# A change to a kernel

A Trainium2 kernel in raw Bass for eight cores. Each change is traced through the code before it is run; then its result is given, and at the end why.

## The inputs

From the reference program:

~~~python
D_MODEL = 1024
BATCH = 1
SEQ = 1024
DEPTH = 1
CONV_CH = D_MODEL
CONV_WIDTH = 31
HEAD_DIM = 128
HEADS_PER_GROUP = 4
ATTN_GROUPS = ((128, 1), (512, 4), (2048, 16))
N_GROUPS = len(ATTN_GROUPS)
N_ATTN_HEADS = HEADS_PER_GROUP * N_GROUPS
ATTN_WIDTH = N_ATTN_HEADS * HEAD_DIM
ATTN_OUT_WIDTH = HEADS_PER_GROUP * HEAD_DIM
BLOCK = 128
D_FF = 2816
EPS = 1e-6
IN_WIDTH = 2 * CONV_CH + 3 * ATTN_WIDTH + 2 * D_MODEL
kernel_name = "hybrid_conformer_dilated_attn_block"
_drawn_inputs = setup_inputs
def setup_inputs(seed: int = 0) -> dict:
    key = jax.random.key(seed)
    ks = jax.random.split(key, 24)
    def w(k, shape, fan_in):
        return jax.random.normal(k, shape, jnp.float32) * (fan_in ** -0.5)
    def gain(k, shape):
        return 1.0 + 0.02 * jax.random.normal(k, shape, jnp.float32)
    def small(k, shape):
        return 0.02 * jax.random.normal(k, shape, jnp.float32)
    Lr = DEPTH
    return {
        "x": jax.random.normal(ks[0], (BATCH, SEQ, D_MODEL), jnp.float32),
        "ffn1_norm": gain(ks[1], (Lr, D_MODEL)),
        "ffn1_w_gate": w(ks[2], (Lr, D_MODEL, D_FF), D_MODEL),
        "ffn1_w_up": w(ks[3], (Lr, D_MODEL, D_FF), D_MODEL),
        "ffn1_w_down": w(ks[4], (Lr, D_FF, D_MODEL), D_FF),
        "mix_norm": gain(ks[5], (Lr, D_MODEL)),
        "w_in": w(ks[6], (Lr, D_MODEL, IN_WIDTH), D_MODEL),
        "conv_dw_kernel": w(ks[7], (Lr, CONV_WIDTH, CONV_CH), CONV_WIDTH),
        "conv_dw_bias": small(ks[8], (Lr, CONV_CH)),
        "conv_ln_gain": gain(ks[9], (Lr, CONV_CH)),
        "conv_ln_bias": small(ks[10], (Lr, CONV_CH)),
        "conv_w_out": w(ks[11], (Lr, CONV_CH, D_MODEL), CONV_CH),
        "attn_w_out": w(ks[12], (Lr, ATTN_OUT_WIDTH, D_MODEL), ATTN_OUT_WIDTH),
        "w_o": w(ks[13], (Lr, D_MODEL, D_MODEL), D_MODEL),
        "ffn2_norm": gain(ks[14], (Lr, D_MODEL)),
        "ffn2_w_gate": w(ks[15], (Lr, D_MODEL, D_FF), D_MODEL),
        "ffn2_w_up": w(ks[16], (Lr, D_MODEL, D_FF), D_MODEL),
        "ffn2_w_down": w(ks[17], (Lr, D_FF, D_MODEL), D_FF),
        "final_norm": gain(ks[18], (D_MODEL,)),
    }
def setup_inputs(seed=0):
    import zlib
    import numpy as np
    out = dict(_drawn_inputs(seed))
    spreads = {}
    factors = {'ffn1_norm': 6.014,
     'mix_norm': 6.257,
     'conv_dw_bias': 34.26,
     'conv_ln_gain': 172.755,
     'conv_ln_bias': 177.68,
     'ffn2_norm': 28.902,
     'final_norm': 24.284}
    for name, (base, spread) in spreads.items():
        noise = np.random.default_rng([zlib.crc32(name.encode()), seed]).standard_normal(out[name].shape)
        drawn = base * np.exp(spread * noise) if base else spread * noise
        out[name] = __import__('jax').numpy.asarray(drawn.astype(out[name].dtype))
    for name, factor in factors.items():
        out[name] = (out[name] * factor).astype(out[name].dtype)
    return out
~~~

## The kernel

This version passes the check below. Parts that the changes do not touch are left out, as marked.

~~~python
from contextlib import ExitStack
import numpy as np
import concourse.bass as bass
from concourse import mybir
F32 = mybir.dt.float32
F32R = mybir.dt.float32r
ALU = mybir.AluOpType
ACT = mybir.ActivationFunctionType
AXX = mybir.AxisListType.X
CORES = 8
P = 128
SEQ = 1024
D_MODEL = 1024
KT = D_MODEL // P
D_FF = 2816
FT = D_FF // P
TAPS = 31
# ... lines 18 to 26 left out
TOKENS = 704
PART = TOKENS // 2
# ... lines 29 to 41 left out
FIRST_TILE = tuple(sum(CHUNKS[:c]) for c in range(len(CHUNKS)))
GRANULE = 512
# ... lines 44 to 49 left out
    for _i in range(_n):
# ... lines 51 to 57 left out
    for _ in range(2):
# ... lines 59 to 61 left out
N_LOADS = len(LOADS)
LANDED = []
for _d, (_, _w) in enumerate(LOADS):
# ... lines 65 to 67 left out
for _d, (_g, _w) in enumerate(LOADS):
# ... lines 69 to 72 left out
    while _first < _w:
# ... lines 74 to 76 left out
        F_OPS.append((_d, _at + _first, _g + _first, _n, _wide))
# ... lines 78 to 90 left out
S_Q = [_take(4) for _ in range(GROUPS)]
for _g in (2, 1, 0):
    S_K[_g] = _take(4)
for _g in (1, 0):
    S_V[_g] = tuple(_take(1) for _ in range(4))
# ... lines 96 to 100 left out
for _n in range(len(FF2) + 1):
    if _n < len(FF2):
        S_UP2.append(_take(KT if FF2[_n] == 512 else KT // 2))
    if _n >= 1:
        S_DOWN2.append(_take(FF2[_n - 1] // P))
N_SLABS = _next
N_DMAS = N_SLABS // 2
SLAB = 1024
# ... lines 109 to 115 left out
for _d in range(N_DMAS):
# ... lines 117 to 120 left out
    _free.append(_slot)
    _before = [_e for _e in range(_d) if SLOT[_e] == _slot]
    SLOT.append(_slot)
    LAST_IN_SLOT.append(_before[-1] if _before else None)
    LOAD_NUMBER.append(len(_before) + 1)
# ... lines 126 to 144 stand in the diff
        BANK_USES.append(BANK_USES[-8])
    B_DOWN.append(len(BANK_USES))
    for _j in range(KT):
        BANK_USES += [("down", KT * _c + _j)] * 2
BANK_FROM = len(BANK_USES) % 8
N_DOWN1 = KT * len(CHUNKS)
# ... lines 151 to 157 stand in the diff
        def sem(name):
            return ctx.enter_context(nc.semaphore(name))
# ... lines 160 to 166 stand in the diff
        slopes = alloc("slopes", [P, N_SLOPES])
        eps = alloc("eps", [P, 1])
        scores_odd = alloc("scores_odd", [P, KEYS])
        rstd = scores_odd[:, 0:TOKENS]
# ... lines 171 to 177 left out
        row_rstd = alloc("row_rstd", [P, 2])
        with ExitStack() as model:
            h_hi = alloc("h_hi", [P, KT, TOKENS], F32R, model)
# ... lines 181 to 186 stand in the diff
            a_hi = alloc("a_hi", [P, SLOTS, P], F32R, attention)
            a_lo = alloc("a_lo", [P, SLOTS, P], F32R, attention)
            n_hi = alloc("n_hi", [P, KT, P], F32R, attention)
            n_lo = alloc("n_lo", [P, KT, P], F32R, attention)
            late_raw = alloc("late_raw", [P, 2, 2 * SLAB], F32, attention)
            alloc("attention_rest", [P, 2 * KT * TOKENS - KEYS - 2 * D_MODEL - 2 * SLOTS * P - 2 * KT * P - 4 * SLAB], F32,
# ... lines 193 to 197 left out
        with ExitStack() as second:
            last_raw = alloc("last_raw", [P, 3, 2 * SLAB], F32, second)
            alloc("attention_place", [P, 2 * KT * TOKENS - 6 * SLAB], F32, second)
            f2_hi = alloc("f2_hi", [P, FT, P], F32R, second)
            f2_lo = alloc("f2_lo", [P, FT, P], F32R, second)
# ... lines 203 to 208 stand in the diff
            f_lo = alloc("f_lo", [P, max(CHUNKS), TOKENS], F32R, ffn1)
            squares2 = alloc("squares2", [P, 2, TOKENS], F32, ffn1)
            gbuf, hid = squares2[:, 0], squares2[:, 1]
            acc = alloc("acc", [P, TOKENS], F32, ffn1)
            half_sum = acc[:, :].rearrange("p (h t) -> p h t", h=2)
        with ExitStack() as mixer:
            with ExitStack() as convolution:
                z = alloc("z", [P, KT, 2, CONV_EACH], F32, convolution)
            with ExitStack() as squares:
                y_square = alloc("y_square", [P, KT, P], F32, squares)
            alloc("z_place", [P, KT, 2, CONV_EACH], F32, mixer)
            with ExitStack() as gating:
                u_gate = alloc("u_gate", [P, 2, 2 * CONV_EACH], F32, gating)
                u_val = alloc("u_val", [P, 2, 2 * CONV_EACH], F32, gating)
            with ExitStack() as queries:
                q_tok = alloc("q_tok", [P, 2, SLOTS * P], F32, queries)
            scores_even = alloc("scores_even", [P, KEYS], F32, mixer)
            s_buf = (scores_even, scores_odd)
            ln_rstd = alloc("ln_rstd", [P, P], F32, mixer)
            k_t = [alloc(f"k_t{g}", [P, SLOTS, BLOCKS[g] * P], F32, mixer) for g in range(GROUPS)]
            q_t = [alloc(f"q_t{g}", [P, SLOTS, P], F32, mixer) for g in range(GROUPS)]
            own_hi = alloc("own_hi", [P, KT, P], F32R, mixer)
            own_lo = alloc("own_lo", [P, KT, P], F32R, mixer)
        with ExitStack() as last:
            mix_a = alloc("mix_a", [P, D_MODEL], F32, last)
            mix = alloc("mix", [P, D_MODEL], F32, last)
            m_hi = alloc("m_hi", [P, KT, P], F32R, last)
            sq_row = alloc("sq_row", [P, 512], F32, last)
            alloc("ln_place", [P, 2 * KT * 2 * CONV_EACH // 2 + KEYS + P - 3 * D_MODEL - 512], F32, last)
            key_raw = alloc("key_raw", [P, 2, 2 * SLAB], F32, last)
            m_lo = alloc("m_lo", [P, KT, P], F32R, last)
            x2 = alloc("x2", [P, D_MODEL], F32, last)
            h2_hi = alloc("h2_hi", [P, KT, P], F32R, last)
            h2_lo = alloc("h2_lo", [P, KT, P], F32R, last)
            g2 = alloc("g2", [P, 2, 512], F32, last)
        ps = ctx.enter_context(nc.psum_tensor("ps", [P, 8, 512], F32))
        def pair(b):
            return ps[:, b % 8:b % 8 + 2, 0:PART]
# ... lines 247 to 250 left out
        def parts(ap):
            return ap.rearrange("p (h t) -> p h t", h=2)
        def conv_columns(ap):
            return ap[:, NEAR:TOKENS].rearrange("p (s j) -> p s j", s=2)[:, :, CONV_FROM:NEAR_EACH]
# ... lines 255 to 266 left out
        HIDDEN_BANKS, DOWN_BANKS = ((7, 2), (0, 1)), (5, 6)
        slab_loaded = [sem(f"slab_loaded{i}") for i in range(N_SLOTS)]
        first_landed = [sem(f"first_landed{i}") for i in range(3)]
        taps_loaded, first_added = sem("taps_loaded"), sem("first_added")
        load_landed = [sem(f"load_landed{i}") for i in range(2)]
# ... lines 272 to 275 left out
            sem("w_made"))
        first_act, second_act = sem("first_act"), sem("second_act")
        normed, t1_made, t3_made, t2_made, t4_made = (
# ... lines 279 to 287 stand in the diff
        mean_ready, rooted, rstd_ready = sem("mean_ready"), sem("rooted"), sem("rstd_ready")
        gate_ready, gate_scaled, gate_act, gate_weighted = (
            sem("gate_ready"), sem("gate_scaled"), sem("gate_act"), sem("gate_weighted"))
        up_ready, hid_made, f_rounded, f_ready = sem("up_ready"), sem("hid_made"), sem("f_rounded"), sem("f_ready")
# ... lines 292 to 322 left out
        def flat(ap):
            return ap.rearrange("p a b -> p (a b)")
        def raw_slot(d):
            n = SLOT[d]
            if n < N_RAW:
                return flat(raw[:, 4 * n:4 * n + 4, :])
# ... lines 329 to 337 left out
        def ring_slab(w, s):
            at = (G_END + 2 * s) % RING
            return flat(w[:, at:at + 2, :])
        def staged(d, first, n, wide=GRANULE):
            at = STAGE * (d % 2) + first
            return raw[:, at:at + n, 0:wide]
        def ringed(w, g, n, wide=GRANULE):
            return w[:, g % RING:g % RING + n, 0:wide]
        def spare(d):
            return flat(staged(d, 0, 3))[:, 0:4 * PART].rearrange("p (k t) -> p k t", k=4)
        first_part, second_part = slice(0, PART), slice(PART, TOKENS)
        def form(n, hi, t):
# ... lines 350 to 352 left out
            k, part = {FORM_B11: (0, first_part), FORM_T4: (0, second_part), FORM_B21: (4, first_part),
# ... lines 354 to 359 left out
        row_temp = squares2[:, :, :].rearrange("p a (h t) -> p (a h) t", h=2)
        def form_temp(n):
            if n == FORM_B11:
                return row_temp
            return spare({FORM_T1: 0, FORM_T3: 1, FORM_T2: 0, FORM_B21: 1, FORM_T4: 0, FORM_B22: 1}[n])
        block = ctx.enter_context(nc.Block())
# ... lines 366 to 373 stand in the diff
                if d < len(X_BEFORE):
# ... lines 375 to 381 stand in the diff
                    if d == D_TILE[PLAIN]:
                        sp.wait_ge(form_ready, FORM_T4 + 1)
                    elif d == D_TILE[PLAIN] + 1:
                        sp.wait_ge(form_ready, FORM_B22 + 1)
                    sp.dma_start(flat(staged(d, 1, 1)), w_slabs[d][:, 0:GRANULE]).then_inc(load_landed[d % 2], 16)
                    sp.dma_start(flat(staged(d, 4, 3)), w_slabs[d][:, GRANULE:4 * GRANULE]).then_inc(load_landed[d % 2], 16)
                else:
                    sp.dma_start(flat(staged(d, 3, 4)), w_slabs[d]).then_inc(load_landed[d % 2], 16)
                if d == 4:
                    sp.dma_start(slopes[:, :], slopes_in).then_inc(slopes_loaded, 16)
            for d in range(N_DMAS):
                if d < N_RAW:
                    sp.wait_ge(granule_split, sum(LOADS[min(N_LOADS - 2 + d, N_LOADS - 1)]))
                else:
                    if d == EXTRA_FROM[0]:
                        sp.wait_ge(v_ready, sum(BLOCKS))
                    if d == EXTRA_FROM[1]:
                        sp.wait_ge(scores_ready, SLOTS * GROUPS)
                    if d == EXTRA_FROM[2]:
                        sp.wait_ge(n_ready, 1)
                    if d == EXTRA_FROM[3]:
                        sp.wait_ge(yc_gated, 4)
                        sp.wait_ge(ya_gated, 2)
                    if LAST_IN_SLOT[d] is not None:
                        sp.wait_ge(slab_split, 2 * LAST_IN_SLOT[d] + 2)
                sp.dma_start(raw_slot(d), w_slabs[N_LOADS + d]).then_inc(slab_loaded[SLOT[d]], 16)
                if d == 2 * N_RAW:
                    sp.wait_ge(product_ready, 7 * (FT - PLAIN))
                    sp.dma_start(dist[:, :], dists).then_inc(dist_loaded, 16)
            for h in range(2):
                sp.wait_ge(final_made[h], 1)
                sp.dma_start(out[:, h * 512:(h + 1) * 512], mix[:, h * 512:(h + 1) * 512]).then_inc(out_stored, 16)
            sp.wait_ge(out_stored, 32)
# ... lines 415 to 421 stand in the diff
                    pool.wait_ge(mean_ready, 1)
                    pool.wait_ge(w_made, FT - PLAIN)
                    p.tensor_copy(acc[:, :], squares2[:, i % 2]).then_inc(square_added, 1)
                else:
                    pool.wait_ge(square_added, i)
                    p.tensor_tensor(acc[:, :], acc[:, :], squares2[:, i % 2], ALU.add).then_inc(square_added, 1)
# ... lines 428 to 432 left out
            for i in range(KT):
                pool.wait_ge(u_gated, i + 1)
                pool.wait_ge(u_scaled, 2 * i + 2)
                p.tensor_tensor(z[:, i].rearrange("p s j -> p (s j)"), u_val[:, i % 2], u_gate[:, i % 2],
                                ALU.mult).then_inc(z_made, 1)
            pool.wait_ge(o_ready, SLOTS)
            pool.wait_ge(gates_ready, 4)
            pool.dma_start(gain_row[:, :], final_gain.to_broadcast([P, D_MODEL])).then_inc(gain_loaded, 16)
        @block.tensor
        def _(pe):
# ... lines 443 to 452 left out
            def wait_bank(b):
                if b >= 8:
                    what, n = BANK_USES[b - 8]
                    freed = {"gate": gate_scaled, "up": hid_made, "down": down_added, "mean": rooted, "P6": u2_made,
                             "P1": first_gate, "P7": u3_made, "P5": w_made, "P4": c21_made}[what]
                    pe.wait_ge(freed, n + 1)
            def both_parts(b, g, k, moving, start, stop):
                hi, lo = w_hi[:, g % RING, cols(k)], w_lo[:, g % RING, cols(k)]
                m_hi, m_lo = moving
                dst = [pair(b)[:, h] for h in range(2)]
# ... lines 463 to 471 left out
            def statistics(n, dst):
                pe.wait_ge(const_loaded, 16)
                pe.wait_ge(square_added if n else first_added, KT)
# ... lines 475 to 480 stand in the diff
                pe.wait_ge(prep_rounded, k + 1)
                for part, start in ((w_hi, k == 0), (w_lo, False)):
                    for w in range(2):
                        for h in range(2):
                            pe.matmul(pair(B_TILE[0] + 2 * w)[:, h], part[:, g, cols(2 * w + k % 2)],
                                      h_hi[:, k, cols(h, PART)], start=start, stop=False)
                pe.wait_ge(prep_ready, k + 1)
                for w, done in enumerate((gate_ready, up_ready)):
                    for h in range(2):
                        end = pe.matmul(pair(B_TILE[0] + 2 * w)[:, h], w_hi[:, g, cols(2 * w + k % 2)],
# ... lines 491 to 502 stand in the diff
                        if k % 4 == 0:
                            first.then_inc(granule_used, 4 if g == 4 else 1)
# ... lines 505 to 517 left out
            def seven_products(i):
                g, b, n = G_TILE[i], B_TILE[i], i - PLAIN
# ... lines 520 to 535 left out
            def down_part(c, j, first_f, end_f):
                n, b, g = CHUNKS[c], B_DOWN[c] + 2 * j, G_DOWN[c] + j
                if first_f == 0:
                    wait_bank(b)
                    if BANK_USES[b - 8] != BANK_USES[b - 7]:
# ... lines 541 to 584 left out
            end.then_inc(mean_ready, 1)
# ... lines 586 to 799 left out
            def hidden_chunk(n):
# ... lines 801 to 804 left out
                for k in range(KT):
# ... lines 806 to 812 left out
                    elif k == (4 if n == 1 else 0):
# ... lines 814 to 838 left out
            def last_down_chunk(n):
                pe.wait_ge(f2_ready, n + 1)
                for h in range(2):
                    for f in range(4 * n, FT):
# ... lines 843 to 845 left out
                        _, end = products(bank(DOWN_BANKS[h]), (f2_hi[:, f], f2_lo[:, f]), weights(s, cols(h, 512)),
# ... lines 847 to 854 left out
                if n + 2 < len(FF2):
                    hidden_chunk(n + 2)
            last_down_chunk(len(FF2) - 1)
# ... lines 858 to 868 stand in the diff
                    d, at, first, n, wide = F_OPS[ops_done[0]]
                    if d == 0 and at < 6:
                        act.wait_ge(first_landed[at - 3], 16)
                    else:
                        act.wait_ge(load_landed[d % 2], LANDED[d])
                    if LOADS[d][1] == STAGE:
                        made = 2 if at < 2 else 1 if at < 4 else 0 if at < 6 else 3
                        if made:
                            act.wait_ge(sums_made, 3 * (D_TILE.index(d) - PLAIN) + made)
                    if first + n > RING:
                        act.wait_ge(granule_used, first + n - RING)
                    a.activation(ringed(w_hi, first, n, wide), staged(d, at, n, wide), ACT.Copy).then_inc(granule_rounded, n)
                    ops_done[0] += 1
            def split_until(n):
                split_to(G_END)
# ... lines 884 to 889 left out
                        act.wait_ge(granule_used, G_END + 2 * s + 2 - RING)
                    a.activation(ring_slab(w_hi, s), raw_slab(s), ACT.Copy).then_inc(slab_rounded, 1)
                    done[0] = s + 1
# ... lines 893 to 908 stand in the diff
            a.activation(parts(rstd[:, :]), pair(B_TILE[0] + 4), ACT.Sqrt, bias=eps[:, :]).then_inc(rooted, 1)
            def round_form(n):
                a.activation(form_hi(n), form_temp(n), ACT.Copy).then_inc(form_rounded, 1)
            def round_hidden1(i):
                act.wait_ge(hid_made, i + 1)
                a.activation(f_hi[:, i - FIRST_TILE[chunk_of(i)]], hid, ACT.Copy).then_inc(f_rounded, 1)
            def chunk_of(i):
                return max(c for c in range(len(CHUNKS)) if FIRST_TILE[c] <= i)
            def second_gate(i):
                act.wait_ge(w_made, i - PLAIN + 1)
                a.activation(gbuf[:, second_part], gbuf[:, second_part], ACT.Silu).then_inc(second_act, 1)
            for i in range(PLAIN):
                split_to(G_TILE[i] + RING)
                act.wait_ge(gate_scaled, i + 1)
                a.activation(gbuf, gbuf, ACT.Silu).then_inc(gate_act, 1)
# ... lines 924 to 926 left out
                split_to(G_TILE[i] + 2 + RING)
# ... lines 928 to 941 left out
            for c, n in enumerate(CHUNKS):
                for i in range(max(PLAIN, FIRST_TILE[c]), FIRST_TILE[c] + n):
                    if i > FIRST_TILE[c]:
                        second_gate(i - 1)
                    split_to(G_TILE[i] + STAGE + 2)
                    if i > FIRST_TILE[c]:
                        round_hidden1(i - 1)
                    split_to(G_TILE[i] + STAGE + 4)
                    act.wait_ge(product_ready, 7 * (i - PLAIN) + 2)
                    act.wait_ge(hid_made, i)
                    a.activation(gbuf[:, first_part], part_bank(B_TILE[i] + 1), ACT.Copy).then_inc(p1_kept, 1)
                    split_to(G_TILE[i] + STAGE + 6)
                    split_to(G_TILE[i] + STAGE + 7)
                    act.wait_ge(first_gate, i - PLAIN + 1)
                    a.activation(gbuf[:, first_part], gbuf[:, first_part], ACT.Silu).then_inc(first_act, 1)
                if c:
                    second_gate(FIRST_TILE[c] + n - 1)
                    split_to(G_DOWN[c] + KT)
# ... lines 960 to 967 left out
            act.wait_ge(mean_ready, 2)
# ... lines 969 to 1058 left out
            a.activation(y_square[:, :, :], y[:, :, :], ACT.Square).then_inc(y_squared, 1)
# ... lines 1060 to 1070 left out
            for i in range(KT):
                a.activation(y[:, i, :], y[:, i, :], ACT.Silu, scale=vec[:, V_LNG + i:V_LNG + i + 1],
                             bias=vec[:, V_LNB + i:V_LNB + i + 1]).then_inc(y_act, 1)
# ... lines 1074 to 1086 left out
            for j in range(4):
                at_slab(S_WO + WO_LAST[j + 1] if j < 3 else S_UP2[0] + 2)
                act.wait_ge(x2_turned, j + 1)
                for k in (2 * j, 2 * j + 1):
                    a.activation(h2_hi[:, k, :], quarter(TURN_BANK[j])[:, k % 2 * P:k % 2 * P + P], ACT.Copy,
                                 scale=vec[:, V_NORM2 + k:V_NORM2 + k + 1]).then_inc(h2_rounded, 1)
            def row_norm(n, made, per_half):
                for h in range(2):
# ... lines 1095 to 1097 left out
                    a.activation(sq_row[:, :], x2[:, h * 512:(h + 1) * 512], ACT.Square,
# ... lines 1099 to 1132 left out
            act.wait_ge(gained, 1)
            a.activation(mix[:, 0:512], mix[:, 0:512], ACT.Copy, scale=row_rstd[:, 1:2]).then_inc(final_made[0], 1)
        @block.vector
# ... lines 1136 to 1141 stand in the diff
                    d, at, first, n, wide = F_OPS[ops_done[0]]
                    dve.wait_ge(granule_rounded, first + n)
                    v.tensor_tensor(ringed(w_lo, first, n, wide), staged(d, at, n, wide),
                                    ringed(w_hi, first, n, wide).bitcast(F32), ALU.subtract).then_inc(granule_split, n)
                    ops_done[0] += 1
            def split_until(n):
                split_to(G_END)
# ... lines 1149 to 1155 left out
            def prep(n, d, gain):
                g = vec[:, gain + d:gain + d + 1]
                if n:
                    v.tensor_scalar(h_hi[:, d], x_t[:, d], g, None, ALU.mult).then_inc(prep_rounded, 1)
# ... lines 1160 to 1179 stand in the diff
            dve.wait_ge(rstd_ready, 1)
            def normalise(dst, k0, n, part):
                for k in range(n):
                    v.scalar_tensor_tensor(dst[:, k], x_t[:, k0 + k, part], vec[:, V_NORM1 + k0 + k:V_NORM1 + k0 + k + 1],
                                           rstd[:, part], ALU.mult, ALU.mult).then_inc(normed, 1)
# ... lines 1185 to 1187 left out
            def second_half_forms(k0):
# ... lines 1189 to 1192 left out
                dve.wait_ge(normed, 8 + k0 + 2)
                v.tensor_tensor(spare(1)[:, k], spare(1)[:, k], half_sum, ALU.subtract).then_inc(t3_made, 1)
                v.tensor_tensor(spare(0)[:, k], half_sum, spare(0)[:, k], ALU.add).then_inc(t2_made, 1)
# ... lines 1196 to 1203 stand in the diff
                dve.wait_ge(gate_act, i + 1)
                v.tensor_tensor(gbuf, gbuf, rstd[:, :], ALU.mult).then_inc(gate_weighted, 1)
                if i == 1:
# ... lines 1207 to 1210 left out
                    second_half_forms(2)
                if i == 3:
                    normalise(spare(1), 4, 4, first_part)
# ... lines 1214 to 1220 stand in the diff
                    rest_of_form(FORM_T1)
                if i == 2:
                    rest_of_form(FORM_T3)
# ... lines 1224 to 1228 left out
                v.tensor_tensor(f_lo[:, i], hid, f_hi[:, i].bitcast(F32), ALU.subtract).then_inc(f_ready, 1)
            dve.wait_ge(f_ready, PLAIN)
            normalise(row_temp, 0, 4, first_part)
            rest_of_form(FORM_B21)
            rest_of_form(FORM_T4)
            def first_sums(i):
                d = D_TILE[i]
                dve.wait_ge(load_landed[d % 2], LANDED[d])
                at = STAGE * (d % 2)
                v.tensor_tensor(staged(d, 2, 2), raw[:, at + 1:at + 5:3, :],
                                staged(d, 6, 1).broadcast_to([P, 2, GRANULE]), ALU.add).then_inc(sums_made, 1)
            def second_sum(i):
                d = D_TILE[i]
                dve.wait_ge(sums_made, 3 * (i - PLAIN) + 1)
                v.tensor_tensor(staged(d, 0, 1), staged(d, 3, 1), staged(d, 1, 1), ALU.add).then_inc(sums_made, 1)
            def third_sum(i):
                d = D_TILE[i]
                dve.wait_ge(sums_made, 3 * (i - PLAIN) + 2)
                v.tensor_tensor(staged(d, 6, 1), staged(d, 0, 1), staged(d, 5, 1), ALU.add).then_inc(sums_made, 1)
            def second_gate(i):
                n, b = i - PLAIN, B_TILE[i]
                dve.wait_ge(product_ready, 7 * n + 7)
                dve.wait_ge(t5_made, n + 1)
                v.tensor_tensor(gbuf[:, second_part], part_bank(b + 3), gbuf[:, second_part], ALU.add).then_inc(w_made, 1)
            def make_hidden(i):
# ... lines 1254 to 1257 left out
                v.tensor_tensor(hid, hid, gbuf, ALU.mult).then_inc(hid_made, 1)
            def rest_of_hidden1(i, f):
                dve.wait_ge(f_rounded, i + 1)
                v.tensor_tensor(f_lo[:, f], hid, f_hi[:, f].bitcast(F32), ALU.subtract).then_inc(f_ready, 1)
            for c, n in enumerate(CHUNKS):
                for i in range(max(PLAIN, FIRST_TILE[c]), FIRST_TILE[c] + n):
                    g, b, u = G_TILE[i], B_TILE[i], i - PLAIN
# ... lines 1265 to 1267 left out
                    split_to(g + STAGE)
                    if i > FIRST_TILE[c]:
                        make_hidden(i - 1)
                    split_to(g + STAGE + 2)
                    dve.wait_ge(p1_kept, u + 1)
                    v.tensor_tensor(half_sum[:, 0], part_bank(b), gbuf[:, first_part], ALU.subtract).then_inc(u2_made, 1)
# ... lines 1274 to 1278 left out
                    v.tensor_tensor(half_sum[:, 1], half_sum[:, 0], part_bank(b + 2), ALU.add).then_inc(u3_made, 1)
# ... lines 1280 to 1282 left out
                    v.tensor_tensor(hid[:, second_part], half_sum[:, 1], part_bank(b + 3), ALU.subtract).then_inc(c22_made, 1)
# ... lines 1284 to 1288 left out
                    v.tensor_tensor(hid[:, first_part], half_sum[:, 1], part_bank(b + 4), ALU.add).then_inc(c21_made, 1)
# ... lines 1290 to 1293 left out
                    v.tensor_tensor(gbuf[:, first_part], part_bank(b + 1), gbuf[:, first_part],
                                    ALU.add).then_inc(first_gate, 1)
                last = FIRST_TILE[c] + n - 1
                following = CHUNKS[c + 1] if c + 1 < len(CHUNKS) else 0
                if c:
                    second_gate(last)
                    split_to(G_DOWN[c] + KT)
                    make_hidden(last)
                for j in range(KT):
                    if c and j == 0:
                        if following:
                            first_sums(last + 1)
                        rest_of_hidden1(last, n - 1)
                    if following and j == (0 if c else 3):
                        if not c:
                            first_sums(last + 1)
                        second_sum(last + 1)
                        third_sum(last + 1)
                    if following and j == (4 if c else 5):
                        first_sums(last + 2)
                        second_sum(last + 2)
                        third_sum(last + 2)
                    split_to(G_DOWN[c] + (j + RING if c or j >= 3 else KT))
# ... lines 1317 to 1319 left out
                    v.scalar_tensor_tensor(parts(x_t[:, j]), pair(B_DOWN[c] + 2 * j), 0.5, parts(x_t[:, j]), ALU.mult,
                                           ALU.add).then_inc(down_added, 1)
# ... lines 1322 to 1336 left out
            v.tensor_scalar(half_rstd[:, :], tok_rstd[:, OWN_BLOCK:OWN_BLOCK + 1], 0.5, None, ALU.mult).then_inc(half_made, 1)
            conv_done = [0]
            def conv_steps(count):
                for n in range(conv_done[0], min(conv_done[0] + count, CONV_STEPS)):
                    i = 2 * (n // (2 * TAPS)) + n % 2
# ... lines 1342 to 1348 stand in the diff
                        dve.wait_ge(z_made, i + 2)
                    if n >= 2:
                        dve.wait_ge(conv_step, n - 1)
                    if o == 0:
                        v.tensor_scalar(y[:, i, :], src, k, vec[:, V_DWB + i:V_DWB + i + 1], ALU.mult,
                                        ALU.add).then_inc(conv_step, 1)
                    else:
                        v.scalar_tensor_tensor(y[:, i, :], src, k, y[:, i, :], ALU.mult, ALU.add).then_inc(conv_step, 1)
# ... lines 1357 to 1359 left out
            for i in range(KT):
                at_slab(S_U + 2 * i)
                for w, dst in enumerate((u_gate, u_val)):
# ... lines 1363 to 1367 left out
                    v.tensor_tensor(two(dst[:, i % 2]), two(bank(U_BANK[i % 2][w])[:, 0:2 * CONV_EACH]),
                                    conv_columns(rstd[:, :]), ALU.mult).then_inc(u_scaled, 1)
# ... lines 1370 to 1373 left out
            def keep_keys(g, m):
                (lo, hi), n = SPAN[g], (2 - g) * SLOTS + m
                dve.wait_ge(k_ready, n + 1)
                v.tensor_tensor(k_t[g][:, m, :], bank(4 + K_UNIT + n)[:, 0:hi - lo], rstd[:, lo:hi],
                                ALU.mult).then_inc(k_made, 1)
# ... lines 1379 to 1386 left out
            dve.wait_ge(slopes_loaded, 16)
            dve.wait_ge(dist_loaded, 16)
            def soften(m):
                for g in range(GROUPS):
# ... lines 1391 to 1393 left out
                    v.scalar_tensor_tensor(s_buf[m % 2][:, at], dist[:, at], slopes[:, n:n + 1],
                                           bank(SCORE_BANKS[m][g])[:, 0:BLOCKS[g] * P], ALU.mult,
                                           ALU.add).then_inc(biased, 1)
# ... lines 1397 to 1399 left out
                v.tensor_scalar(neg_max[:, m:m + 1], denom[:, m:m + 1], -SCALE, None, ALU.mult).then_inc(max_negated, 1)
# ... lines 1401 to 1442 left out
            v.tensor_tensor(y[:, :, :], y[:, :, :], over_tiles(ln_rstd[:, :]), ALU.mult).then_inc(y_scaled, 1)
# ... lines 1444 to 1450 left out
            for h in range(2):
# ... lines 1452 to 1454 left out
                v.scalar_tensor_tensor(mix_a[:, at], gates[:, 1, at], 1.0, bank(YA_BANKS[h]), ALU.add,
                                       ALU.mult).then_inc(ya_gated, 1)
# ... lines 1457 to 1460 left out
            for j in range(4):
# ... lines 1462 to 1465 left out
                v.scalar_tensor_tensor(mix[:, at], gates[:, 0, at], 1.0, quarter(YC_BANK[j]), ALU.add,
                                       ALU.mult).then_inc(yc_gated, 1)
                dve.wait_ge(ya_gated, j // 2 + 1)
                dve.wait_ge(yc_gated, j + 1)
                v.tensor_tensor(mix[:, at], mix[:, at], mix_a[:, at], ALU.add).then_inc(mixed, 1)
# ... lines 1471 to 1474 left out
            def rest_of_h2(j):
                dve.wait_ge(h2_rounded, 2 * j + 2)
                for k in (2 * j, 2 * j + 1):
                    v.scalar_tensor_tensor(h2_lo[:, k, :], quarter(TURN_BANK[j])[:, k % 2 * P:k % 2 * P + P],
                                           vec[:, V_NORM2 + k:V_NORM2 + k + 1], h2_hi[:, k, :].bitcast(F32),
                                           ALU.mult, ALU.subtract).then_inc(h2_ready, 1)
            for j in range(5):
                if j < 4:
# ... lines 1483 to 1485 left out
                    v.scalar_tensor_tensor(x2[:, at], quarter(WO_BANK[j]), 0.5, x_own[:, at], ALU.mult,
                                           ALU.add).then_inc(x2_made, 1)
# ... lines 1488 to 1490 left out
            def row_factor(n):
                dve.wait_ge(row_squared, 2 * n + 2)
                v.tensor_tensor(row_sq[:, n, 0:1], row_sq[:, n, 0:1], row_sq[:, n, 1:2], ALU.add).then_inc(row_summed, 1)
# ... lines 1494 to 1498 left out
            def weigh_hidden(n):
# ... lines 1500 to 1503 left out
                v.scalar_tensor_tensor(f2[:, n % 2, 0:FF2[n]], bank(HIDDEN_BANKS[n % 2][1])[:, 0:FF2[n]], row_rstd[:, 0:1],
                                       g2[:, n % 2, 0:FF2[n]], ALU.mult, ALU.mult).then_inc(f2_made, 1)
# ... lines 1506 to 1522 left out
            for h in range(2):
                at = slice(h * 512, (h + 1) * 512)
                dve.wait_ge(down2_ready, h + 1)
                v.scalar_tensor_tensor(x2[:, at], bank(DOWN_BANKS[h]), 0.5, x2[:, at], ALU.mult, ALU.add).then_inc(x3_made, 1)
            dve.wait_ge(gain_loaded, 16)
            for h in range(2):
                at = slice(h * 512, (h + 1) * 512)
                dve.wait_ge(x3_made, h + 1)
                v.tensor_tensor(mix[:, at], x2[:, at], gain_row[:, at], ALU.mult).then_inc(gained, 1)
# ... lines 1532 to 1534 left out
            v.tensor_scalar(mix[:, 512:1024], mix[:, 512:1024], row_rstd[:, 1:2], None, ALU.mult).then_inc(final_made[1], 1)
def _shape_constants():
    consts = np.zeros((P, N_CONST), np.float32)
# ... lines 1538 to 1550 left out
def _distances(core):
    tokens = _column_tokens(core)
    query = tokens[OWN:OWN + P, None]
    cols = []
    for g, (lo, hi) in enumerate(SPAN):
        key = tokens[None, lo:hi]
        back = query - key
        steps = back // DILATION[g]
        valid = (key >= 0) & (back >= 0) & (back % DILATION[g] == 0) & (steps <= P)
        cols.append(np.where(valid, steps, MASKED))
    return np.concatenate(cols, axis=1).astype(np.float32)
def _columns(w, first):
    return w[:, first:first + P].reshape(KT, P, P).transpose(1, 0, 2).reshape(P, SLAB)
def _loads(t):
    gate, up, down = (t[n][0] for n in ("ffn1_w_gate", "ffn1_w_up", "ffn1_w_down"))
# ... lines 1566 to 1580 left out
def _slabs(t):
# ... lines 1582 to 1611 left out
    rows = t["conv_w_out"][0].reshape(2, 4, P, 4, 256)
    for j in range(4):
        for half in range(2):
            yield rows[half, :, :, j].transpose(1, 0, 2).reshape(P, SLAB)
    rows = t["w_o"][0].reshape(2, 4, P, 4, 256)
    for j, half in WO_ORDER:
        yield rows[half, :, :, j].transpose(1, 0, 2).reshape(P, SLAB)
    gate, up, down = (t[n][0] for n in ("ffn2_w_gate", "ffn2_w_up", "ffn2_w_down"))
    for n in range(len(FF2) + 1):
        if n < len(FF2):
            first, wide = 512 * n, FF2[n]
            both = np.stack([w[:, first:first + wide].reshape(KT, P, wide) for w in (gate, up)], axis=2)
            per = SLAB // (2 * wide)
            both = both.reshape(KT // per, per, P, 2 * wide)
            for s in range(KT // per):
                yield both[s].transpose(1, 0, 2).reshape(P, SLAB)
# ... lines 1628 to 1631 left out
def kernel(**inputs):
    import concourse.bacc as _bacc
    from concourse.bass_utils import run_bass_kernel_spmd as _run
    t = {name: np.asarray(a) for name, a in inputs.items()}
    w_slabs = np.zeros((N_LOADS + N_DMAS, P, 2 * SLAB), np.float32)
    for d, load in enumerate(_loads(t)):
        w_slabs[d] = load
    for s, slab in enumerate(_slabs(t)):
        w_slabs[N_LOADS + s // 2, :, s % 2 * SLAB:(s % 2 + 1) * SLAB] = slab
    feature_cols = [t[n].reshape(KT, P).T for n in
                    ("ffn1_norm", "mix_norm", "ffn2_norm", "conv_ln_gain", "conv_ln_bias", "conv_dw_bias")]
    taps = t["conv_dw_kernel"][0].reshape(TAPS, KT, P).transpose(2, 1, 0).reshape(P, KT * TAPS)
# ... lines 1644 to 1650 stand in the diff
    }
    in_maps = []
    for core in range(CORES):
        x_cols = np.zeros((D_MODEL, TOKENS), np.float32)
# ... lines 1655 to 1663 stand in the diff
    r = _run(nc, in_maps, core_ids=list(range(CORES)))
    result = np.empty((1, SEQ, D_MODEL), np.float32)
    for core in range(CORES):
        first = WINDOW * (core // 2) + core % 2
        result[0, first:first + WINDOW:2] = r.results[core]["out_rows"]
    return result
~~~

## The check

Each version is built for the chip and then run in the instruction-level simulator with its race detector on. The run must end, and the outputs must be finite and agree with the reference within bounds. A version can fail by a data race, a semaphore race, a deadlock, NaN or inf, wrong values, a read of memory that it has not written, or a refusal by the build. The simulator fills memory that was never written with NaN and refuses most reads of bytes that still belong to an earlier tile. The race detector takes semaphore waits and drains, with what follows from them, as order. Queue order serves between TensorE's matmuls and transposes, except in the row-tile case below; on another engine it does not order a compute instruction's write after an earlier compute instruction's read, whatever the distance. It also counts as data races, when nothing orders them, two engines on one PSUM bank and 32-partition quadrant, reads included; two matmuls from different row tiles of one tiling mode into one bank and quadrant; and two Pool instructions in which different Q7 cores both read or both write the same 16 partitions, the cores being counted from each operand's start partition. A wait on an engine's compute instruction covers its earlier compute instructions. Most reads of SBUF or PSUM bytes last written under another tensor's name are refused, padding included.

## Change 1, to the kernel above

~~~diff
--- before.py
+++ after.py
@@ -126,19 +126,25 @@
 N_SLOTS = N_RAW + sum(len(_slots) for _slots in EXTRA_SLOTS)
 X_BEFORE = (0, 4, 6, 7)
 V_NORM1, V_MIX, V_NORM2, V_LNG, V_LNB, V_DWB = range(0, 48, 8)
-V_TAPS = 48
-N_VEC = V_TAPS + KT * TAPS
+N_VEC = 48
+N_WARM = 6
 C_IDENT, C_MEAN = 0, P
 N_CONST = 2 * P
 N_SLOPES = SLOTS * GROUPS
-BANK_USES, B_TILE, B_DOWN = [], [], []
+BANK_USES, B_TILE, B_UP, B_DOWN = [], [], [], []
 for _c, _n in enumerate(CHUNKS):
     for _i in range(FIRST_TILE[_c], FIRST_TILE[_c] + _n):
         B_TILE.append(len(BANK_USES))
         if _i < PLAIN:
-            BANK_USES += [("gate", _i)] * 2 + [("up", _i)] * 2
+            BANK_USES += [("gate", _i)] * 2
+            if _i == 1:
+                BANK_USES += BANK_USES[-8:-4]
+            B_UP.append(len(BANK_USES))
+            BANK_USES += [("up", _i)] * 2
             if _i == 0:
                 BANK_USES += [("mean", 0)] * 2
+            elif _i == 1:
+                BANK_USES += BANK_USES[-8:-6]
         else:
             BANK_USES += [(_what, _i - PLAIN) for _what in ("P6", "P1", "P7", "P5", "P4")]
     if len(BANK_USES) % 2:
@@ -151,7 +157,7 @@
 FORM_T1, FORM_T3, FORM_T2, FORM_B21, FORM_T4, FORM_B11, FORM_B22 = range(7)
 UNITS = [("q", 1), ("q", 2), ("q_t", 1), ("q", 3), ("q_t", 2), ("q_t", 3)] + [("k", _n + 1) for _n in range(SLOTS * GROUPS)]
 Q_UNIT, Q_T_UNIT, K_UNIT = (0, 1, 3), (2, 4, 5), 6
-def build_block(nc, x_in, w_slabs, vecs, consts, slopes_in, dists, final_gain, out):
+def build_block(nc, first_in, x_in, w_slabs, taps_in, consts, slopes_in, dists, final_gain, out):
     with ExitStack() as ctx:
         def alloc(name, shape, dt=F32, scope=ctx):
             return scope.enter_context(nc.sbuf_tensor(name, shape, dt))
@@ -160,7 +166,7 @@
         raw = alloc("raw", [P, 2 * STAGE, GRANULE])
         w_hi = alloc("w_hi", [P, RING, GRANULE], F32R)
         w_lo = alloc("w_lo", [P, RING, GRANULE], F32R)
-        vec = alloc("vec", [P, N_VEC])
+        taps = alloc("taps", [P, KT * TAPS])
         const = alloc("const", [P, N_CONST])
         ident = const[:, C_IDENT:C_IDENT + P]
         mean_ones = const[:, C_MEAN:C_MEAN + P]
@@ -181,6 +187,9 @@
             h_lo = alloc("h_lo", [P, KT, TOKENS], F32R, model)
             t_hi = alloc("t_hi", [P, 3, 4, PART], F32R, model)
             t_lo = alloc("t_lo", [P, 3, 4, PART], F32R, model)
+        with ExitStack() as opening:
+            alloc("h_first", [P, 2 * KT * TOKENS], F32, opening)
+            squares1 = alloc("squares1", [P, KT, TOKENS], F32, opening)
         with ExitStack() as attention:
             p_t = alloc("p_t", [P, KEYS], F32, attention)
             gates = alloc("gates", [P, 2, D_MODEL], F32, attention)
@@ -203,6 +212,9 @@
             alloc("x_own_place", [P, sum(BLOCKS) * SLOTS * P + D_MODEL - 2 * FT * P], F32, second)
             later_raw = alloc("later_raw", [P, 2 * SLAB], F32, second)
         alloc("h_place", [P, 2 * KT * TOKENS + 24 * PART])
+        with ExitStack() as loading:
+            first_load = alloc("first_load", [P, N_VEC + TOKENS], F32, loading)
+        vec = alloc("vec", [P, N_VEC])
         with ExitStack() as ffn1:
             x_t = alloc("x_t", [P, KT, TOKENS], F32, ffn1)
             f_hi = alloc("f_hi", [P, max(CHUNKS), TOKENS], F32R, ffn1)
@@ -279,9 +291,9 @@
             sem("normed"), sem("t1_made"), sem("t3_made"), sem("t2_made"), sem("t4_made"))
         form_rounded, form_ready = sem("form_rounded"), sem("form_ready")
         slab_rounded, slab_split, slab_used = sem("slab_rounded"), sem("slab_split"), sem("slab_used")
-        vec_loaded, const_loaded, slopes_loaded = sem("vec_loaded"), sem("const_loaded"), sem("slopes_loaded")
+        const_loaded, slopes_loaded = sem("const_loaded"), sem("slopes_loaded")
         dist_loaded, gain_loaded = sem("dist_loaded"), sem("gain_loaded")
-        eps_made, table_loaded = sem("eps_made"), sem("table_loaded")
+        eps_made, table_loaded, zeros_made = sem("eps_made"), sem("table_loaded"), sem("zeros_made")
         x_loaded = [sem(f"x_loaded{d}") for d in range(KT)]
         prep_rounded, prep_ready = sem("prep_rounded"), sem("prep_ready")
         squared, square_added = sem("squared"), sem("square_added")
@@ -366,8 +378,9 @@
         @block.sync
         def _(sp):
             for i in range(4):
-                sp.dma_start(flat(staged(0, 3 + i, 1)), w_slabs[0][:, i * GRANULE:(i + 1) * GRANULE]).then_inc(
-                    first_landed[i] if i < 3 else load_landed[0], 16)
+                if i < 2:
+                    sp.dma_start(flat(staged(0, 3 + i, 1)), w_slabs[0][:, i * GRANULE:(i + 1) * GRANULE]).then_inc(
+                        first_landed[i], 16)
                 d = 2 * i + 1
                 sp.dma_start(x_t[:, d], x_in[d]).then_inc(x_loaded[d], 16)
             for d in range(1, N_LOADS):
@@ -375,7 +388,7 @@
                     sp.wait_ge(x_loaded[X_BEFORE[d]], 16)
                 if d == 2:
                     sp.dma_start(const[:, :], consts).then_inc(const_loaded, 16)
-                    sp.dma_start(vec[:, V_TAPS:N_VEC], vecs[:, V_TAPS:N_VEC]).then_inc(taps_loaded, 16)
+                    sp.dma_start(taps[:, :], taps_in).then_inc(taps_loaded, 16)
                 if d >= 2:
                     sp.wait_ge(granule_split, sum(LOADS[d - 2]))
                 if LOADS[d][1] == STAGE:
@@ -415,7 +428,6 @@
         @block.gpsimd
         def _(pool):
             p = nc.gpsimd
-            pool.dma_start(vec[:, 0:V_TAPS], vecs[:, 0:V_TAPS]).then_inc(vec_loaded, 16)
             for i in range(KT):
                 pool.wait_ge(squared, KT + i + 1)
                 if i == 0:
@@ -475,6 +487,9 @@
                 for h in range(2):
                     end = pe.matmul(dst(h), mean_ones, acc[:, cols(h, PART)], start=True, stop=True)
                 return end
+            pe.wait_ge(zeros_made, 1)
+            for _ in range(N_WARM):
+                pe.matmul(pair(B_TILE[0] + 4)[:, 0], gbuf[:, 0:P], gbuf[:, first_part], start=True, stop=True)
             for k in range(KT):
                 g = k // 2
                 pe.wait_ge(granule_split, g + 1)
@@ -491,12 +506,13 @@
                                         h_lo[:, k, cols(h, PART)], start=False, stop=k == KT - 1)
                     if k == KT - 1:
                         end.then_inc(done, 1)
-            statistics(0, lambda h: pair(B_TILE[0] + 4)[:, h]).then_inc(mean_ready, 1)
             def plain_tile(i):
                 for w, done in enumerate((gate_ready, up_ready)):
-                    b = B_TILE[i] + 2 * w
+                    b = B_UP[i] if w else B_TILE[i]
                     wait_bank(b)
                     for k in range(KT):
+                        if i == 1 and w == 0 and k == 2:
+                            statistics(0, lambda h: pair(B_TILE[0] + 4)[:, h]).then_inc(mean_ready, 1)
                         g = G_TILE[i] + 2 * w + k // 4
                         pe.wait_ge(granule_split, g + 1)
                         first, end = both_parts(b, g, k % 4, (h_hi[:, k], h_lo[:, k]), k == 0, k == KT - 1)
@@ -858,11 +874,15 @@
         @block.scalar
         def _(act):
             a = nc.scalar
-            act.dma_start(x_t[:, 0], x_in[0]).then_inc(x_loaded[0], 16)
+            act.dma_start(first_load[:, :], first_in).then_inc(x_loaded[0], 16)
             act.wait_ge(eps_made, 1)
             a.activation(row_rstd[:, 0:1], eps[:, :], ACT.Copy).then_inc(table_loaded, 1)
             for d in range(2, KT, 2):
                 act.dma_start(x_t[:, d], x_in[d]).then_inc(x_loaded[d], 16)
+                if d < KT - 2:
+                    i = d // 2 + 1
+                    act.dma_start(flat(staged(0, 3 + i, 1)), w_slabs[0][:, i * GRANULE:(i + 1) * GRANULE]).then_inc(
+                        first_landed[i] if i < 3 else load_landed[0], 16)
             done, ops_done = [0], [0]
             def split_to(g):
                 while ops_done[0] < len(F_OPS) and F_OPS[ops_done[0]][2] < g:
@@ -893,16 +913,24 @@
             def at_slab(s):
                 split_until(s + N_W)
             def square(n, i):
-                if i >= 2:
-                    act.wait_ge(square_added if n else first_added, i - 1)
-                a.activation(squares2[:, i % 2], x_t[:, i], ACT.Square).then_inc(squared, 1)
+                if n and i >= 2:
+                    act.wait_ge(square_added, i - 1)
+                a.activation(squares2[:, i % 2] if n else squares1[:, i], x_t[:, i], ACT.Square).then_inc(squared, 1)
             split_to(1)
-            act.wait_ge(vec_loaded, 16)
             for d in range(KT):
+                if d in (2, 6):
+                    split_to(2 if d == 2 else 4)
                 act.wait_ge(x_loaded[d], 16)
                 a.activation(h_hi[:, d], x_t[:, d], ACT.Copy,
                              scale=vec[:, V_NORM1 + d:V_NORM1 + d + 1]).then_inc(prep_rounded, 1)
-                split_to(min(d + 2, 4))
+                if d == 2:
+                    square(0, 0)
+                    square(0, 1)
+                elif d == 3:
+                    split_to(3)
+                    square(0, 2)
+                    square(0, 3)
+            for d in range(4, KT):
                 square(0, d)
             split_to(RING)
             act.wait_ge(mean_ready, 1)
@@ -1136,6 +1164,7 @@
         def _(dve):
             v = nc.vector
             v.memset(eps[:, :], EPS).then_inc(eps_made, 1)
+            v.memset(gbuf[:, first_part], 0.0).then_inc(zeros_made, 1)
             done, ops_done = [0], [0]
             def split_to(g):
                 while ops_done[0] < len(F_OPS) and F_OPS[ops_done[0]][2] < g:
@@ -1160,20 +1189,29 @@
                 dve.wait_ge(prep_rounded, KT * n + d + 1)
                 v.scalar_tensor_tensor(h_lo[:, d], x_t[:, d], g, h_hi[:, d].bitcast(F32), ALU.mult,
                                        ALU.subtract).then_inc(prep_ready, 1)
+            def add_square(d):
+                dve.wait_ge(squared, d + 1)
+                if d == 1:
+                    v.tensor_tensor(acc[:, :], squares1[:, 0], squares1[:, 1], ALU.add).then_inc(first_added, 2)
+                else:
+                    dve.wait_ge(first_added, d)
+                    v.tensor_tensor(acc[:, :], acc[:, :], squares1[:, d], ALU.add).then_inc(first_added, 1)
             split_to(1)
             for d in range(KT):
+                if d in (2, 6):
+                    split_to(2 if d == 2 else 4)
                 dve.wait_ge(x_loaded[d], 16)
-                if d == 0:
-                    dve.wait_ge(vec_loaded, 16)
                 prep(0, d, V_NORM1)
-                split_to(min(d + 2, 4))
-                if d == 1:
-                    dve.wait_ge(squared, 2)
-                    v.tensor_tensor(acc[:, :], squares2[:, 0], squares2[:, 1], ALU.add).then_inc(first_added, 2)
-                elif d:
-                    dve.wait_ge(squared, d + 1)
-                    dve.wait_ge(first_added, d)
-                    v.tensor_tensor(acc[:, :], acc[:, :], squares2[:, d % 2], ALU.add).then_inc(first_added, 1)
+                if d == 2:
+                    add_square(1)
+                elif d == 3:
+                    split_to(3)
+                    add_square(2)
+                    add_square(3)
+            for d in (4, 5, 6):
+                add_square(d)
+            split_to(6)
+            add_square(7)
             split_to(RING)
             dve.wait_ge(rooted, 1)
             v.reciprocal(rstd[:, :], rstd[:, :]).then_inc(rstd_ready, 1)
@@ -1196,8 +1234,6 @@
             for i in range(PLAIN):
                 split_to(G_TILE[i] + RING)
                 dve.wait_ge(gate_ready, i + 1)
-                if i == 0:
-                    dve.wait_ge(first_added, KT)
                 v.tensor_tensor(parts(gbuf), pair(B_TILE[i]), parts(rstd[:, :]), ALU.mult).then_inc(gate_scaled, 1)
                 if i == 1:
                     normalise(spare(1), 0, 4, second_part)
@@ -1214,7 +1250,7 @@
                 split_to(G_TILE[i] + 2 + RING)
                 dve.wait_ge(up_ready, i + 1)
                 dve.wait_ge(gate_weighted, i + 1)
-                v.tensor_tensor(parts(hid), pair(B_TILE[i] + 2), parts(gbuf), ALU.mult).then_inc(hid_made, 1)
+                v.tensor_tensor(parts(hid), pair(B_UP[i]), parts(gbuf), ALU.mult).then_inc(hid_made, 1)
                 if i == 0:
                     normalise(spare(0), 0, 4, first_part)
                 if i == 1:
@@ -1342,7 +1378,7 @@
                     o = n % (2 * TAPS) // 2
                     at = (TAPS + 1) // 2 - o // 2
                     src = z[:, i, o % 2, at:at + P]
-                    k = vec[:, V_TAPS + i * TAPS + TAPS - 1 - o:V_TAPS + i * TAPS + TAPS - o]
+                    k = taps[:, i * TAPS + TAPS - 1 - o:i * TAPS + TAPS - o]
                     if n == 0:
                         dve.wait_ge(taps_loaded, 16)
                     if n % (2 * TAPS) == 0:
@@ -1644,7 +1680,7 @@
     consts, slope_cols = _shape_constants()
     shared = {
         "w_slabs": w_slabs,
-        "vecs": np.ascontiguousarray(np.concatenate(feature_cols + [taps], axis=1)),
+        "taps_in": np.ascontiguousarray(taps),
         "consts": consts,
         "slopes_in": slope_cols,
         "final_gain": np.ascontiguousarray(t["final_norm"].reshape(1, D_MODEL)),
@@ -1655,9 +1691,10 @@
         for col, token in enumerate(_column_tokens(core)):
             if token >= 0:
                 x_cols[:, col] = t["x"][0, token]
-        in_maps.append({"x_in": x_cols.reshape(KT, P, TOKENS), "dists": _distances(core), **shared})
+        x_cols = x_cols.reshape(KT, P, TOKENS)
+        in_maps.append({"first_in": np.concatenate(feature_cols + [x_cols[0]], axis=1), "x_in": x_cols, "dists": _distances(core), **shared})
     nc = _bacc.Bacc("TRN2", target_bir_lowering=False, num_devices=CORES)
-    names = ("x_in", "w_slabs", "vecs", "consts", "slopes_in", "dists", "final_gain")
+    names = ("first_in", "x_in", "w_slabs", "taps_in", "consts", "slopes_in", "dists", "final_gain")
     args = [nc.dram_tensor(n, in_maps[0][n].shape, F32, kind="ExternalInput").ap() for n in names]
     out = nc.dram_tensor("out_rows", (P, D_MODEL), F32, kind="ExternalOutput").ap()
     build_block(nc, *args, out)
~~~

### Trace

1. Hunks in order.
   - Constants: `V_TAPS` goes and `N_VEC = 48`. `N_WARM = 6` and `B_UP` are new, and `BANK_USES` gets filler for tile 1.
   - `build_block` takes `first_in` and `taps_in`; `taps` takes the place of the large `vec`.
   - `squares1` is laid behind a `h_first` placeholder; `first_load` is opened and closed, then `vec` and `x_t` are allocated.
   - `vec_loaded` becomes `zeros_made`.
   - SP loads two first granules instead of four; ACT's queue loads the other two. Taps go to their own tensor. The Pool DMA of `vec` is removed.
   - PE gets six warm matmuls, and `statistics(0)` moves into tile 1. `b` uses `B_UP`.
   - ACT's first DMA fills `first_load`. Splits and squares are reordered into `squares1`.
   - DVE gets a memset of `gbuf`, `add_square`, and loses one wait on `first_added`. `hid` reads `B_UP`.
   - The conv tap scalar is read from `taps`; the host arrays follow.

2. Banks. Tile 0 gives gate 0,1, up 2,3 and mean 4,5, so the length is 6. Tile 1 gate is at 6,7, length 8. `BANK_USES[-8:-4]` copies entries 0 to 3, length 12. `B_UP[1] = 12`, banks 4,5, and entries 4,5 are `("mean", 0)`, so `wait_bank(12)` waits `rooted` >= 1. The tail adds `[-8:-6]` at length 14, entries 6,7, giving 16. Tile 2 gate is then b = 16, looking at entry 8, gate 0; its up at 18 looks at entry 10, up 0. Physical banks 0 to 3 match those users. Gate 6,7 passes to entries 14,15, gate 1, so the next user of those banks waits for the right reader. The bank table holds.

3. Does moving `statistics` close a cycle? DVE waits `rooted` before it scales gate 0. ACT makes `rooted` after `mean_ready` >= 1. PE gives that in tile 1, gate, at k = 2. To get there PE passes tile 0's up (finished inside prep) and granule `G_TILE[1]` for k = 0,1. `wait_bank(6)` returns at once because 6 < 8. DVE has run `split_to(RING)` before its `rooted` wait, and ACT has run its own before `mean_ready`; neither needs gate 0 scaled. The definitions of `RING` and `G_TILE` are left out, but the first four granules serve prep, and a following one must lie within the ring for its `split_to(RING)`. `statistics` also waits `first_added` >= 8: increments are 2 at d = 1, then six of 1, total 8. No cycle appears.

4. Squares. ACT order: `square(0,0)` and `square(0,1)` at d = 2, then 2 and 3 at d = 3, then 4 to 7. `squared` reaches 8. DVE's `add_square(d)` waits `squared` >= d + 1 and, except at d = 1, `first_added` >= d; for d = 2 it is 2 already, for d = 7 it is 7. At DVE's `split_to(6)` ACT still has granules 4 and 5 to round, in its `split_to(RING)`, after squares that now wait on nothing. Load 1 needs SP only. It moves on. `squares1` covers 8 × 704 = 5632 floats above h_hi and h_lo, inside the t_hi/t_lo area of 24 × 352 = 8448. The t writers come after the adds through `rooted` and the `normed` chain. That closes.

5. Is `load_landed[0]` met by two different DMAs? On ACT's queue, d = 2 gives i = 2, `first_landed[2]`; d = 4 gives i = 3, `load_landed[0]`; d = 6 is excluded. SP's load 2 also adds to `load_landed[0]`, but only after `granule_split` reaches `sum(LOADS[0])`, which requires the granule from i = 3 to have been read. The increments are ordered.

6. Warm matmuls. They read `gbuf[:, 0:128]` and `gbuf[:, 0:352]`, written whole by the memset and awaited through `zeros_made`. The output is bank 4, 352 fp32 columns, with start and stop set. The next PE writer of bank 4 is `statistics`, also with start. The first later writer of `gbuf` is DVE at gate 0, behind `gate_ready`, which covers the earlier matmuls. With the squares gone from `squares2`, the removed `first_added` wait no longer guards anything there.

7. Taps: `taps[:, i*31 + 30 - o]` matches the old column less 48, the tensor holds 8 × 31 = 248 columns, and `taps_loaded` is awaited at n = 0. Nothing amiss.

8. The new names for the vectors: who writes `vec`? The allocations are
   `first_load = alloc("first_load", [P, N_VEC + TOKENS], F32, loading)`
   then, after `loading` closes, `vec = alloc("vec", [P, N_VEC])` under `ctx`, then `x_t = alloc("x_t", [P, KT, TOKENS], F32, ffn1)`. So `vec` takes the first 192 bytes per partition of `first_load`, and `x_t[:, 0]` takes the next 2816 bytes, which is exactly the rest. The removed lines were the writes under the proper names: Pool's `vec[:, 0:V_TAPS]` DMA and ACT's `x_t[:, 0]` DMA. Only `act.dma_start(first_load[:, :], first_in)` remains.

9. Is the order at least right? `x_loaded[0]` covers the whole DMA and both ACT and DVE wait 16 at d = 0, before any `vec` read, so the missing `vec_loaded` waits open no race. The values are right too: `feature_cols` gives 6 × 8 = 48 columns, then `x_cols[0]`.

10. Is the name right? The first read is ACT's `a.activation(h_hi[:, d], x_t[:, d], ACT.Copy, scale=vec[:, V_NORM1 + d:...])` at d = 0. Both operands lie in bytes last written under `first_load`. The check refuses such a read. No printed line writes `vec` anywhere, nor `x_t[:, 0]` before that read. The reuse by `spare`, `row_temp` and `half_sum` is by views of one tensor, and the `*_place` allocations are spacers, so they do not read across names.

11. Weighing. Banks, warm matmuls, squares, load semaphores and the moved statistics close. The cross-name read is met on every schedule, at ACT's first prep instruction, before any result exists. The forecast is a refused read of bytes belonging to another tensor. The remaining doubt is whether the refusal applies to names overlaid on purpose in this way.

Verdict before the run: it reads memory that it has not written, or goes out of bounds (chance of passing: 14 in 100).

### Result

The version read memory that it had not written, or went out of bounds.

~~~text
RuntimeError: Attempt to read data for sbuf tensor x_t (id: 49) accessed memory that's potentially conflicting with
  - first_load (line 163, 
~~~

## Trying a fix

Steps 8 and 10 found this. The message's `x_t` (id 49) is the operand of ACT's first `h_hi` activation; `first_load` is the name its bytes were written under. Line 163, where the text is cut, belongs to `first_load`. `vec` has the same slip.

~~~diff
--- before.py
+++ after.py
@@ -213,9 +213,8 @@
             later_raw = alloc("later_raw", [P, 2 * SLAB], F32, second)
         alloc("h_place", [P, 2 * KT * TOKENS + 24 * PART])
-        with ExitStack() as loading:
-            first_load = alloc("first_load", [P, N_VEC + TOKENS], F32, loading)
-        vec = alloc("vec", [P, N_VEC])
         with ExitStack() as ffn1:
-            x_t = alloc("x_t", [P, KT, TOKENS], F32, ffn1)
+            first_load = alloc("first_load", [P, N_VEC + KT * TOKENS], F32, ffn1)
+            vec = first_load[:, 0:N_VEC]
+            x_t = first_load[:, N_VEC:N_VEC + KT * TOKENS].rearrange("p (k t) -> p k t", k=KT)
             f_hi = alloc("f_hi", [P, max(CHUNKS), TOKENS], F32R, ffn1)
             f_lo = alloc("f_lo", [P, max(CHUNKS), TOKENS], F32R, ffn1)
@@ -224,4 +223,5 @@
             acc = alloc("acc", [P, TOKENS], F32, ffn1)
             half_sum = acc[:, :].rearrange("p (h t) -> p h t", h=2)
+        alloc("vec_place", [P, N_VEC])
         with ExitStack() as mixer:
             with ExitStack() as convolution:
@@ -875,5 +875,5 @@
         def _(act):
             a = nc.scalar
-            act.dma_start(first_load[:, :], first_in).then_inc(x_loaded[0], 16)
+            act.dma_start(first_load[:, 0:N_VEC + TOKENS], first_in).then_inc(x_loaded[0], 16)
             act.wait_ge(eps_made, 1)
             a.activation(row_rstd[:, 0:1], eps[:, :], ACT.Copy).then_inc(table_loaded, 1)
~~~

The DMA and all reads of `vec` and `x_t` now use `first_load`. It holds 48 + 8 × 704 = 5680 floats, the old total, so no address moves. `vec_place` keeps later mixer and last tensors off the 48 columns. The risks are a left-out line that needs `x_t` as a tensor rather than a view, an ownership test coarser than bytes, and a second fault hidden by the early stop. Chance of passing: 84 in 100.

The patched version passed the check.

The pass confirms that one name over unchanged addresses satisfies the ownership check and that no second fault was hidden. The patch only quiets the check: the program moves and computes the same bytes, with no added order and nothing given up. `vec`, named in the first try as the same slip, is mended as a view too. No run tested each hunk alone, and the patched version was not run on a chip.

## Why change 1 failed

The rule comes from the check: most reads of bytes last written under another tensor's name are refused. Before the change, `vec` and `x_t` were each filled by DMAs under their own names, so writer and reader matched.

Only the checker objects, as far as the code shows: the layouts coincide, and both ACT and DVE wait `x_loaded[0]` at 16, which by the Trainium skill's DMA page means all data has landed.

The trace in hindsight. Steps 8 to 10 decided it: the overlaid allocations, the sound wait and values, then the refused name.

Step 4 is false in "Load 1 needs SP only". For `d = 1` SP waits `x_loaded[X_BEFORE[d]]`, and `X_BEFORE[1]` is 4; `x_t[:, 4]` is loaded from ACT's queue. ACT issues it before its first split, so no cycle follows.

Step 3 rested on left-out values of `RING` and `G_TILE` ("must lie within the ring"). The doubt in step 11, whether the refusal applies to names overlaid on purpose in this way, is settled: it does. The patched version keeps the bank, warm-matmul and square changes, so its pass bears out in the simulator the ordering that steps 2 to 7 closed.

To carry over. When bytes are written under one tensor's name and read under another's, as when one DMA fills two adjacent tensors through a third name overlaid on them, check for each read under which name its bytes were last written. Matching addresses and a correct semaphore wait do not satisfy this checker.
